# A change to a kernel

A Trainium2 kernel in raw Bass. Each change is traced through the code before it is run; then its result is given, and at the end why.

## The inputs

From the reference program:

~~~python
D_MODEL = 1024
BATCH = 1
SEQ = 512
DEPTH = 2
MLA_HEADS = 8
MLA_NOPE = 64
MLA_ROPE = 32
MLA_V = 64
Q_LORA = 256
KV_LORA = 256
DIFF_HEADS = 4
DIFF_D = 64
D_FF = 4 * D_MODEL
MLA_WIDTH = MLA_HEADS * MLA_V
DIFF_WIDTH = DIFF_HEADS * 2 * DIFF_D
D_MIX = MLA_WIDTH + DIFF_WIDTH
OFF_CQ = 0
OFF_CKV = OFF_CQ + Q_LORA
OFF_KR = OFF_CKV + KV_LORA
OFF_DQ = OFF_KR + MLA_ROPE
OFF_DK = OFF_DQ + DIFF_HEADS * 2 * DIFF_D
OFF_DV = OFF_DK + DIFF_HEADS * 2 * DIFF_D
P_IN = OFF_DV + DIFF_HEADS * 2 * DIFF_D
Q_BLOCK = 128
ROPE_THETA = 10000.0
EPS = 1e-6
SUBLN_EPS = 1e-5
kernel_name = "hybrid_mla_diffattn_alibi_encoder"
_drawn_inputs = setup_inputs
def setup_inputs(seed: int = 0) -> dict:
    key = jax.random.key(seed)
    ks = jax.random.split(key, 18)
    f32 = jnp.float32
    L = DEPTH
    def w(k, shape, fan_in):
        return jax.random.normal(k, shape, f32) * (fan_in ** -0.5)
    def gain(k, shape):
        return 1.0 + 0.01 * jax.random.normal(k, shape, f32)
    return {
        "x": jax.random.normal(ks[0], (BATCH, SEQ, D_MODEL), f32),
        "w_in": w(ks[1], (L, D_MODEL, P_IN), D_MODEL),
        "g_mix": gain(ks[2], (L, D_MODEL)),
        "g_q": gain(ks[3], (L, Q_LORA)),
        "g_kv": gain(ks[4], (L, KV_LORA)),
        "w_uq": w(ks[5], (L, Q_LORA, MLA_HEADS * (MLA_NOPE + MLA_ROPE)), Q_LORA),
        "w_ukv": w(ks[6], (L, KV_LORA, MLA_HEADS * (MLA_NOPE + MLA_V)), KV_LORA),
        "lam_q1": 0.1 * jax.random.normal(ks[7], (L, DIFF_D), f32),
        "lam_k1": 0.1 * jax.random.normal(ks[8], (L, DIFF_D), f32),
        "lam_q2": 0.1 * jax.random.normal(ks[9], (L, DIFF_D), f32),
        "lam_k2": 0.1 * jax.random.normal(ks[10], (L, DIFF_D), f32),
        "g_sub": gain(ks[11], (L, 2 * DIFF_D)),
        "w_out": w(ks[12], (L, D_MIX, D_MODEL), D_MIX),
        "g_mlp": gain(ks[13], (L, D_MODEL)),
        "w_up": w(ks[14], (L, D_MODEL, D_FF), D_MODEL),
        "w_down": w(ks[15], (L, D_FF, D_MODEL), D_FF),
        "g_final": gain(ks[16], (D_MODEL,)),
    }
def setup_inputs(seed=0):
    import zlib
    import numpy as np
    out = dict(_drawn_inputs(seed))
    spreads = {}
    factors = {'g_mix': 5.301,
     'g_q': 8.0,
     'g_kv': 8.0,
     'lam_q2': 4.606,
     'g_sub': 26.975,
     'g_mlp': 5.051,
     'g_final': 32.244}
    for name, (base, spread) in spreads.items():
        noise = np.random.default_rng([zlib.crc32(name.encode()), seed]).standard_normal(out[name].shape)
        drawn = base * np.exp(spread * noise) if base else spread * noise
        out[name] = __import__('jax').numpy.asarray(drawn.astype(out[name].dtype))
    for name, factor in factors.items():
        out[name] = (out[name] * factor).astype(out[name].dtype)
    return out
~~~

## The kernel

This version passes the check below. Parts that the changes do not touch are left out, as marked.

~~~python
import math
from contextlib import ExitStack
import concourse.bass as bass
from concourse import mybir
F32 = mybir.dt.float32
F32R = mybir.dt.float32r
ALU = mybir.AluOpType
ACT = mybir.ActivationFunctionType
AX_X = mybir.AxisListType.X
P = 128
SEQ, D_MODEL, DEPTH = 512, 1024, 2
KD = D_MODEL // P
TT = SEQ // P
MLA_HEADS, NOPE, ROPE, MLA_V = 8, 64, 32, 64
LORA = 256
KC = LORA // P
DIFF_HEADS, DIFF_D = 4, 64
D_FF = 4 * D_MODEL
QK = NOPE + ROPE
# ... lines 20 to 25 left out
EPS, SUBLN_EPS = 1e-6, 1e-5
ROPE_THETA = 10000.0
FC = 4
CHUNKS = D_FF // (FC * P)
BLK = 1024
NEGD = SEQ + (TT - 1) * P
C_TABQ, C_TABK, C_NEGD = 0, SEQ, 2 * SEQ
C_SIGN = C_NEGD + NEGD
C_INIT = C_SIGN + DEPTH
C_GSC = C_INIT + DEPTH
C_W = C_GSC + DEPTH
G_MIX, G_MLP = 0, DEPTH * KD
G_FINAL = 2 * DEPTH * KD
G_Q = G_FINAL + KD
G_KV = G_Q + DEPTH * KC
G_SUB = G_KV + DEPTH * KC
G_ROWS = G_SUB + DEPTH
# ... lines 43 to 45 left out
STEPS = DSTEPS + MSTEPS
LATENT_USES = ["cq0", "cq1", "ckv0", "ckv1", "kr"]
HEAD_USES = [f"{d}{g}" for g in range(DIFF_HEADS) for d in ("dk", "dq")]
FIRST_USES = HEAD_USES[:4]
# ... lines 50 to 53 left out
        for use in (f"dk{g}", f"dq{g}"):
# ... lines 55 to 57 left out
    for n, use in enumerate(("q0", "kp0", "v0", "v1", "v2", "q1", "v3")):
# ... lines 59 to 74 left out
FILL_USES = [u for n in range(STEPS) for u in ended(n)]
LAST_Q = f"q{MLA_HEADS - 1}"
HALVES = list(range(KD // 2, KD)) + list(range(KD // 2))
OUTM_USES = [f"outm{j}" for j in HALVES]
# ... lines 79 to 85 left out
MLP_USES = [f"{kind}{c}_{i}" for kind, c in mlp_order() for i in range(FC if kind == "up" else KD)]
EARLY_USES = LATENT_USES + FIRST_USES + FILL_USES
# ... lines 88 to 94 stand in the diff
BANK_USES = [0] * 4
for u in USES:
    NTH[u] = BANK_USES[BANK[u]]
    BANK_USES[BANK[u]] += 1
MISC = ["mix_c", "mix_b", "q_c", "q_b", "kv_c", "kv_b"]
# ... lines 100 to 102 left out
MISC_AT = {m: k for k, m in enumerate(MISC)}
BLOCKS = [(u, 0) for u in LATENT_USES] + [("dv", b) for b in range(TT)] + [(u, 0) for u in HEAD_USES]
# ... lines 105 to 108 left out
BLOCK_AT = {b: k for k, b in enumerate(BLOCKS)}
NBLK = len(BLOCKS)
STAGES = 2
RING = 4
SLOTS = RING + 1
OUTD_AT, OUTM_AT = BLOCK_AT[("outd", 0)], BLOCK_AT[("outm", 2)]
SLOT = [b % RING if b < OUTD_AT else
# ... lines 116 to 122 left out
    before = [a for a in range(b) if slots[a] == slots[b]]
# ... lines 124 to 127 left out
def trunk(nc, x, w_in, g_mix, g_q, g_kv, w_uq, w_ukv, lam_q1, lam_k1, lam_q2, lam_k2,
          g_sub, w_out, g_mlp, w_up, w_down, g_final, cst, out):
    at_byte = [16512]
    def place(name, shape, dt, at=None):
        size = 4 * int(math.prod(shape[1:]))
        if at is None:
            at = at_byte[0]
            at_byte[0] += -(-size // 32) * 32
        return nc.alloc_sbuf_tensor_at(name, shape, dt, offset=at)
# ... lines 137 to 139 left out
    region = at_byte[0]
# ... lines 141 to 147 left out
    kb = 1024
    v_pack = place("v_pack", [P, TT, MLA_HEADS, 2, MLA_V], F32R, region - 24 * kb)
    q_pack = place("q_pack", [P, 2, 2, SEQ], F32R, region + 16 * kb)
    k_pack = place("k_pack", [P, 4, 2, SEQ], F32R, region + 24 * kb)
# ... lines 152 to 157 stand in the diff
    stage = place("stage", [P, STAGES, BLK], F32)
    w_at = at_byte[0]
    w_hi = place("w_hi", [P, SLOTS, BLK], F32R)
# ... lines 161 to 163 left out
    scratch = at_byte[0] - 16 * kb
# ... lines 165 to 170 left out
    tmp_y = place("tmp_y", [P, 2, SEQ], F32)
    rb = place("rb", [P, SEQ], F32)
    krf = place("krf", [P, SEQ], F32)
    consts = place("consts", [P, C_W], F32)
    ident = place("ident", [P, P], F32)
    ones = place("ones", [P, P], F32)
# ... lines 177 to 179 left out
    rs = place("rs", [P, TT], F32)
    rs_mix = place("rs_mix", [P, TT], F32)
    g_rows = place("g_rows", [P, P], F32, region + 16 * kb)
    g_cols = place("g_cols", [P, G_ROWS], F32)
    gsl = place("gsl", [P, DEPTH], F32)
    lam_r = place("lam_r", [4, 2, DIFF_D], F32, region + 17 * kb)
    lam_s = place("lam_s", [4, 4], F32)
    lam_b = place("lam_b", [P, DEPTH], F32)
# ... lines 188 to 190 left out
    tabq = consts[:, C_TABQ:C_TABQ + SEQ]
    tabk = consts[:, C_TABK:C_TABK + SEQ]
    sign = consts[0:4, C_SIGN:C_SIGN + DEPTH]
# ... lines 194 to 199 stand in the diff
            per_layer[id(sem)] = per
            counters.append(sem)
            return sem
        def once(name):
            return ctx.enter_context(nc.semaphore(name))
        stage_full = [once(f"stage_full{s}") for s in range(STAGES)]
        w_hi_made, w_lo_made = counter("w_hi_made", NBLK), counter("w_lo_made", NBLK)
        proj_done = counter("proj_done", len(USES))
        bank_free = [counter(f"bank{b}_free", BANK_USES[b]) for b in range(4)]
        misc_done, misc_free = counter("misc_done", len(MISC)), counter("misc_free", len(MISC))
        u_hi_made, u_lo_made = counter("u_hi_made", 2 * KD), counter("u_lo_made", 2 * KD)
        sq_ready, ss_acc = counter("sq_ready", 2 * KD + 2 * KC), counter("ss_acc", 2 * KD + 2 * KC)
        pow_done, diag_ready = counter("pow_done", 4 + DIFF_HEADS), counter("diag_ready", 4 + DIFF_HEADS)
# ... lines 213 to 223 left out
        tr_done, pt_hi_made, pt_lo_made = (counter(n, STEPS) for n in ("tr_done", "pt_hi_made", "pt_lo_made"))
        o_half = counter("o_half", MLA_HEADS)
# ... lines 226 to 235 stand in the diff
            return bank_free[BANK[use]]
        def read_out(l, use):
            return freed(use), val(freed(use), l, NTH[use] + 1)
        def taken(l, use):
            return freed(use), val(freed(use), l, NTH[use])
        def stream_ready(l, j):
            return read_out(l - 1, f"down{CHUNKS - 1}_{j}")
# ... lines 243 to 300 left out
        block = ctx.enter_context(nc.Block())
        @block.sync
# ... lines 303 to 313 stand in the diff
                    dst = stage[:, s, :]
                    if name == "dv":
# ... lines 316 to 333 left out
                    else:
# ... lines 335 to 337 left out
                            base = {"cq": OFF_CQ, "ckv": OFF_CKV, "dk": OFF_DK, "dq": OFF_DQ}[name[:-1]]
                            w, c0 = w_in, base + int(name[-1]) * P
# ... lines 340 to 348 stand in the diff
            nc.gpsimd.memset(ones[:, :], 1.0).then_inc(consts_made, 1)
            nc.gpsimd.memset(mhalf[:, :], -0.5).then_inc(consts_made, 1)
# ... lines 351 to 356 stand in the diff
            for l in layers(pool):
                power(l, MISC_AT["mix_c"], 0, rs_mix)
                power(l, MISC_AT["q_c"], 1, rs)
                power(l, MISC_AT["kv_c"], 2, rs)
                for g in range(DIFF_HEADS):
                    power(l, MISC_AT[f"sub{g}_c"], 3 + g, rs)
                power(l, MISC_AT["mlp_c"], 3 + DIFF_HEADS, rs)
# ... lines 364 to 379 stand in the diff
                act.wait_ge(*block_used(l, previous(b)))
                hi, st, parts = block_parts(b)
                for d, f, n in parts:
                    last = nc.scalar.activation(hi(w_hi, s)[:, :, d:d + n], st(r)[:, :, f:f + n], ACT.Copy)
                last.then_inc(w_hi_made, 1)
            def square(l, n, src):
                act.wait_ge(ss_acc, val(ss_acc, l, n - 1))
# ... lines 387 to 392 left out
            def t1(l, i):
                act.wait_ge(coef_ready, val(coef_ready, l, i + 1))
                t = 2 * (i % 3) + 1
                nc.scalar.activation(e_slot(t), e_slot(t), ACT.Copy, scale=coefs[:, t:t + 1]).then_inc(t1_ready, 1)
# ... lines 397 to 418 left out
            def gen(l, use):
# ... lines 420 to 425 left out
                elif use[0] == "v":
                    tt = int(use[1:])
# ... lines 428 to 430 left out
                elif use[0] == "k":
# ... lines 432 to 434 left out
                    if j == 1:
                        act.wait_ge(misc_done, val(misc_done, l, MISC_AT[f"pv{DIFF_HEADS - 1}"] + 1))
# ... lines 437 to 440 left out
                elif use[0] == "q":
# ... lines 442 to 444 left out
                    nc.scalar.activation(q_tile(hd)[0], tmp_y[0:QK, 0, :], ACT.Copy).then_inc(q_hi_made, 1)
            def pv_out(l, g):
                act.wait_ge(misc_done, val(misc_done, l, MISC_AT[f"pv{g}"] + 1))
                if g < DIFF_HEADS:
                    act.wait_ge(o_lo_made, val(o_lo_made, l, g))
                    nc.scalar.activation(tmp_s[:, 0, :], MISC_BANK[:, :], ACT.Copy)
                    nc.scalar.activation(tmp_s[:, 1, :], MISC_BANK[:, :], ACT.Square).then_inc(misc_free, 1)
                else:
                    act.wait_ge(misc_free, val(misc_free, l, MISC_AT[f"pv{g}"]))
                    nc.scalar.activation(tmp_s[0:MLA_V, 1, :], MISC_BANK[MLA_V:P, :], ACT.Copy).then_inc(o_half, 1)
            def o_split(l, n, t):
                if n < DIFF_HEADS:
                    act.wait_ge(misc_free, val(misc_free, l, MISC_AT[f"sub{n}_b"] + 1))
# ... lines 458 to 464 stand in the diff
                for j in range(KD):
                    act.wait_ge(*stream_ready(l, j))
                    if j == 0:
                        act.wait_ge(proj_done, val(proj_done, l - 1, USE[f"up{CHUNKS - 1}_{FC - 1}"] + 1))
# ... lines 469 to 474 stand in the diff
                        act.wait_ge(proj_done, val(proj_done, l, USE[use] + 1))
                        nc.scalar.activation(krf[0:2 * ROPE, :], bank[BANK[use]][2 * ROPE:4 * ROPE, :], ACT.Copy
                                             ).then_inc(kr_half, 1)
                    else:
                        act.wait_ge(*read_out(l, use))
# ... lines 480 to 487 stand in the diff
                    act.wait_ge(dv_done, val(dv_done, l, TT))
                    nc.scalar.activation(dv_hi[:, tt, :], DV_BANKS[tt][:, :], ACT.Copy, scale=rs_mix[:, tt:tt + 1]
                                         ).then_inc(dv_hi_made, 1)
                for use in FIRST_USES:
# ... lines 492 to 537 left out
                for j in HALVES[KD // 2:]:
                    act.wait_ge(proj_done, val(proj_done, l, USE[OUTM_USES[-1]] + 1))
# ... lines 540 to 543 left out
                for kind, c in mlp_order():
                    for i in range(FC):
# ... lines 546 to 550 left out
                        if kind == "up":
                            act.wait_ge(hid_f, val(hid_f, l, f + 1))
                            if i == 0:
                                if c >= 2:
                                    act.wait_ge(proj_done, val(proj_done, l, USE[f"down{c - 2}_{KD - 1}"] + 1))
                            nc.scalar.activation(hid_hi[:, c % 2, i, :], tmp_y[:, 1, :], ACT.Copy).then_inc(hid_hi_made, 1)
                            f += 1
# ... lines 558 to 563 stand in the diff
            def link(l, ins):
                chain[0] += 1
                ins.then_inc(chain_done, 1)
                dve.wait_ge(chain_done, val(chain_done, l, chain[0]))
            def split(l, b):
                s, r = SLOT[b], STAGE[b]
                dve.wait_ge(w_hi_made, val(w_hi_made, l, b + 1))
                if BLOCKS[b][0] == "kr":
                    dve.wait_ge(*block_used(l, previous(b)))
                hi, st, parts = block_parts(b)
                for d, f, n in parts:
                    dst = (hi(w_hi, s)[:, :, 2 * ROPE + d:2 * ROPE + d + n] if BLOCKS[b][0] == "kr"
                           else hi(w_lo, s)[:, :, d:d + n])
                    last = nc.vector.tensor_tensor(dst, st(r)[:, :, f:f + n],
                                                   hi(w_hi, s)[:, :, d:d + n].bitcast(F32), ALU.subtract)
                last.then_inc(w_lo_made, 1)
            def add_square(l, n, first):
                dve.wait_ge(sq_ready, val(sq_ready, l, n + 1))
                if first:
                    nc.vector.tensor_copy(ss[:, :], tmp_s[:, n % 2, :]).then_inc(ss_acc, 1)
                else:
                    dve.wait_ge(ss_acc, val(ss_acc, l, n))
                    nc.vector.tensor_tensor(ss[:, :], ss[:, :], tmp_s[:, n % 2, :], ALU.add).then_inc(ss_acc, 1)
            def stat_col(l, m, count, eps):
                dve.wait_ge(misc_done, val(misc_done, l, m + 1))
                nc.vector.tensor_scalar(rc[:, :], MISC_BANK[:, 0:TT], 1.0 / count, eps, ALU.mult, ALU.add
                                        ).then_inc(misc_free, 1)
            def stat_diag(l, k, src):
                dve.wait_ge(pow_done, val(pow_done, l, k + 1))
                for tt in range(TT):
                    last = nc.vector.tensor_scalar(diag[:, tt, :], ident[:, :], src[:, tt:tt + 1], None, ALU.mult)
                last.then_inc(diag_ready, 1)
            def stat_row(l, m, dst):
                dve.wait_ge(misc_done, val(misc_done, l, m + 1))
                nc.vector.tensor_copy(dst, MISC_BANK[:, :]).then_inc(misc_free, 1)
                dve.wait_ge(misc_free, val(misc_free, l, m + 1))
# ... lines 600 to 659 left out
            def gen_low(l, use):
# ... lines 661 to 667 left out
                elif use[0] == "v":
                    tt = int(use[1:])
# ... lines 670 to 680 left out
                elif use[0] == "q":
                    hd = int(use[1:])
                    dve.wait_ge(q_hi_made, val(q_hi_made, l, hd + 1))
                    nc.vector.tensor_tensor(q_tile(hd)[1], tmp_y[0:QK, 0, :], q_tile(hd)[0].bitcast(F32), ALU.subtract).then_inc(q_lo_made, 1)
# ... lines 685 to 688 left out
            def pv_out(l, g):
# ... lines 690 to 693 left out
                nc.vector.tensor_tensor(tmp_s[p:p + MLA_V, 0, :], MISC_BANK[0:MLA_V, :], tmp_s[0:MLA_V, 1, :], ALU.add
                                        ).then_inc(misc_free, 1)
            def stream_low(l, k, j):
                dve.wait_ge(u_hi_made, val(u_hi_made, l, KD + k + 1))
# ... lines 698 to 723 stand in the diff
                    dve.wait_ge(u_hi_made, val(u_hi_made, l, j + 1))
                    nc.vector.scalar_tensor_tensor(out=u_low(j), in0=h[:, j, :], scalar=cols(g_cols, G_MIX + j, l, KD),
# ... lines 726 to 731 stand in the diff
                for k, use in enumerate(LATENT_USES):
                    b = bank[BANK[use]]
                    dve.wait_ge(proj_done, val(proj_done, l, USE[use] + 1))
                    if use != "kr":
                        nc.vector.tensor_tensor(e_t[:, k, :], b[:, :], rb[:, :], ALU.mult).then_inc(freed(use), 1)
                        if use == "cq1":
# ... lines 738 to 743 stand in the diff
                                                ).then_inc(freed(use), 1)
                        dve.wait_ge(*read_out(l, use))
                        link(l, nc.vector.tensor_tensor(krf[0:2 * ROPE, :], krf[0:2 * ROPE, :], ck[0:2 * ROPE, :], ALU.mult))
# ... lines 747 to 777 stand in the diff
                for tt in range(TT):
                    dve.wait_ge(dv_hi_made, val(dv_hi_made, l, tt + 1))
                    nc.vector.scalar_tensor_tensor(out=dv_lo[:, tt, :], in0=DV_BANKS[tt][:, :], scalar=rs_mix[:, tt:tt + 1],
                                                   in1=dv_hi[:, tt, :].bitcast(F32), op0=ALU.mult, op1=ALU.subtract
                                                   ).then_inc(dv_lo_made, 1)
# ... lines 783 to 788 stand in the diff
                        lo_pt(l, n - 3)
                    if 0 < n <= DSTEPS:
# ... lines 791 to 858 left out
                for kind, c in mlp_order():
                    for i in range(FC):
                        if kind == "up":
# ... lines 862 to 865 left out
                            dve.wait_ge(*read_out(l, use))
# ... lines 867 to 870 left out
                        else:
                            for j in (2 * i, 2 * i + 1):
                                use = f"down{c}_{j}"
                                dve.wait_ge(proj_done, val(proj_done, l, USE[use] + 1))
# ... lines 875 to 878 left out
                        elif l + 1 < DEPTH:
                            split(l + 1, b + RING - NBLK)
                        b += 1
                        if kind == "up":
                            dve.wait_ge(hid_hi_made, val(hid_hi_made, l, f))
                            nc.vector.tensor_tensor(hid_lo[:, c % 2, i, :], tmp_y[:, 1, :], hid_hi[:, c % 2, i, :].bitcast(F32),
                                                    ALU.subtract).then_inc(hid_lo_made, 1)
                assert chain[0] == CHAIN, chain[0]
# ... lines 887 to 907 stand in the diff
                for t, ((a_hi, a_lo), (b_hi, b_lo)) in enumerate(terms):
                    for m, (a, b) in enumerate(((a_hi, b_hi), (a_hi, b_lo), (a_lo, b_hi))):
                        mm = nc.tensor.matmul(acc, a, b, start=first and t == 0 and m == 0,
                                              stop=last and t == len(terms) - 1 and m == 2)
                return mm
            def wtile(s, k, w=P):
                return w_hi[:, s, k * w:(k + 1) * w], w_lo[:, s, k * w:(k + 1) * w]
            def u(k):
                return u_hi[:, k, :], u_low(k)
            def stat_c(l, m, src=None):
                pe.wait_ge(misc_free, val(misc_free, l, m))
                for tt in range(TT):
                    mm = nc.tensor.matmul(MISC_BANK[:, tt:tt + 1], (ss[:, tt * P:(tt + 1) * P] if src is None
                                                                   else src[:, tt * P:(tt + 1) * P]),
                                          ones[:, 0:1], start=True, stop=True)
                mm.then_inc(misc_done, 1)
            def stat_b(l, m, k):
                pe.wait_ge(diag_ready, val(diag_ready, l, k + 1))
                pe.wait_ge(misc_free, val(misc_free, l, m))
                nc.tensor.matmul(MISC_BANK[:, :], ones[:, :], diag.rearrange("p t c -> p (t c)"), start=True, stop=True
                                 ).then_inc(misc_done, 1)
# ... lines 929 to 949 left out
            def turn(l, n):
# ... lines 951 to 956 left out
                for kt in range(TT):
                    mm = nc.tensor.transpose(TR_BANKS[n % 2][:, kt * P:(kt + 1) * P], e_slot(t)[:, kt * P:(kt + 1) * P],
                                             ident[:, :])
                mm.then_inc(tr_done, 1)
            def values(l, g):
# ... lines 962 to 973 left out
                for kt in range(TT):
                    for pt in (pt_hi, pt_lo):
                        mm = nc.tensor.matmul(MISC_BANK[:, :], v_pack[:, kt, hd, :, :].rearrange("p a c -> p (a c)"),
# ... lines 977 to 980 left out
            def head_sum(l, use, part):
                high, low = block_ready(l, BLOCK_AT[(use, 0)])
                pe.wait_ge(*high)
                pe.wait_ge(*low)
                pe.wait_ge(*taken(l, use))
                for t in part:
                    mm = three(bank[BANK[use]][:, :], [(wtile(SLOT[BLOCK_AT[(use, 0)]], t), u(t))], t == 0, t == KD - 1)
                if part[-1] == KD - 1:
                    mm.then_inc(proj_done, 1)
            def out_sum(l, use, part):
# ... lines 991 to 996 left out
                for t in part:
# ... lines 998 to 1000 left out
                    mm = three(bank[BANK[use]][:, :], [(w, o_tile(n))], t == 0, t == TT - 1)
                if part[-1] == TT - 1:
                    mm.then_inc(proj_done, 1)
            def latent_sum(l, use):
                pe.wait_ge(*taken(l, use))
                acc = bank[BANK[use]][:, :]
                i = int(use.lstrip("vqkp"))
                terms = []
                for k in range(KC):
# ... lines 1010 to 1017 left out
                    wv = [t[:, s, :] for t in (w_hi, w_lo)]
                    if use[0] == "k":
                        terms.append((tuple(w[:, i * P:(i + 1) * P] for w in wv), (c_hi[:, KC + k, :], c_lo[:, KC + k, :])))
                    else:
                        terms.append((tuple(c[:, KC + k, i * P:(i + 1) * P] for c in (c_hi, c_lo)),
# ... lines 1023 to 1071 stand in the diff
                    s = SLOT[BLOCK_AT[("dv", b)]]
                    for tt in range(TT):
                        for k in range(2):
                            kk = 2 * b + k
                            mm = three(DV_BANKS[tt][:, :], [((u(kk)[0][:, tt * P:(tt + 1) * P],
                                                              u(kk)[1][:, tt * P:(tt + 1) * P]),
# ... lines 1078 to 1090 stand in the diff
                    if n + 2 < DSTEPS:
                        scores_diff(l, n + 2, 0)
# ... lines 1093 to 1124 left out
                def up_sum(l, c, i, part):
# ... lines 1126 to 1130 left out
                    for k in part:
                        if c == 0:
                            pe.wait_ge(u_lo_made, val(u_lo_made, l, KD + k + 1))
                        mm = three(bank[BANK[use]][:, :], [(wtile(SLOT[BLOCK_AT[(f"up{c}", i)]], HALVES[k]), u(HALVES[k]))],
# ... lines 1135 to 1139 left out
                for i in range(FC - 1):
                    up_sum(l, 0, i, range(KD // 2, KD))
                    if i == 0:
                        pe.wait_ge(ss_acc, val(ss_acc, l, 2 * KD + 2 * KC))
# ... lines 1144 to 1147 left out
                for kind, c in mlp_order()[1:]:
                    for i in range(FC):
# ... lines 1150 to 1154 left out
                        pe.wait_ge(w_hi_made, val(w_hi_made, l, BLOCK_AT[key] + 1))
                        pe.wait_ge(w_lo_made, val(w_lo_made, l, BLOCK_AT[key] + 1))
                        for j in range(2):
                            use = f"down{c}_{2 * i + j}"
                            pe.wait_ge(*taken(l, use))
                            for t in range(FC):
                                if i == 0 and j == 0:
                                    pe.wait_ge(hid_lo_made, val(hid_lo_made, l, c * FC + t + 1))
                                w = tuple(x[:, s, t * 256 + j * P:t * 256 + (j + 1) * P] for x in (w_hi, w_lo))
# ... lines 1164 to 1181 stand in the diff
        "g_sub", "w_out", "g_mlp", "w_up", "w_down", "g_final"]
def shape_constants(np):
# ... lines 1184 to 1189 left out
    scale = f(QK ** -0.5)
# ... lines 1191 to 1219 left out
~~~

## The check

Each version is built for the chip and then run in the instruction-level simulator with its race detector on. The run must end, and the outputs must be finite and agree with the reference within bounds. A version can fail by a data race, a semaphore race, a deadlock, NaN or inf, wrong values, a read of memory that it has not written, or a refusal by the build. The simulator fills memory that was never written with NaN and refuses most reads of bytes that still belong to an earlier tile.

## Change 1, to the kernel above

~~~diff
--- before.py
+++ after.py
@@ -88,7 +88,7 @@
 USES = EARLY_USES + OUTM_USES + MLP_USES
 USE = {u: k for k, u in enumerate(USES)}
 BANK = {}
-for names, banks in ((EARLY_USES, (0, 1)), (OUTM_USES + MLP_USES, (0, 1, 2, 3))):
+for names, banks in ((LATENT_USES, (0, 1, 2, 3)), (FIRST_USES + FILL_USES, (1, 0)), (OUTM_USES + MLP_USES, (0, 1, 2, 3))):
     for k, u in enumerate(names):
         BANK[u] = banks[k % len(banks)]
 NTH = {}
@@ -152,6 +152,7 @@
     hid_hi = place("hid_hi", [P, 2, FC, SEQ], F32R, region + 16 * kb)
     hid_lo = place("hid_lo", [P, 2, FC, SEQ], F32R, region + 32 * kb)
     xin = place("xin", [P, TT, D_MODEL], F32, region)
+    gh = place("gh", [P, KD, SEQ], F32, region - 32 * kb)
     yout = place("yout", [P, TT, D_MODEL], F32, region + 32 * kb)
     c_hi = place("c_hi", [P, 2 * KC, SEQ], F32R)
     c_lo = place("c_lo", [P, 2 * KC, SEQ], F32R)
@@ -194,6 +195,7 @@
     with ExitStack() as ctx:
         bank = [ctx.enter_context(nc.psum_tensor(f"bank{b}", [P, SEQ], F32)) for b in range(8)]
         MISC_BANK, SC_BANKS, TR_BANKS, DV_BANKS = bank[5], bank[2:5], bank[6:8], [bank[2], bank[3], bank[6], bank[7]]
+        Y_BANKS = ([bank[b] for b in (4, 6, 7, 0)], [bank[b] for b in (1, 2, 3, 5)])
         per_layer, counters = {}, []
         def counter(name, per):
             sem = ctx.enter_context(nc.semaphore(name))
@@ -226,10 +228,11 @@
         o_hi_made, o_lo_made = counter("o_hi_made", KD), counter("o_lo_made", KD)
         hid_f, hid_hi_made, hid_lo_made = (counter(n, CHUNKS * FC) for n in ("hid_f", "hid_hi_made", "hid_lo_made"))
         chain_done = counter("chain_done", CHAIN)
-        c_in, x_in, g_in, consts_made = once("c_in"), once("x_in"), once("g_in"), once("consts_made")
+        x_in = [once(f"x_in{j}") for j in range(KD // 2)]
+        c_in, g_in, lam_in, consts_made = once("c_in"), once("g_in"), once("lam_in"), once("consts_made")
         xt_done, gt_done, gt_copied = once("xt_done"), once("gt_done"), once("gt_copied")
         lam_e, lam_m, lam_done = once("lam_e"), once("lam_m"), once("lam_done")
-        y_ready, yt_done, y_copied, y_out = once("y_ready"), once("yt_done"), once("y_copied"), once("y_out")
+        gh_made, yt_done, y_left, y_right, y_out = (once(n) for n in ("gh_made", "yt_done", "y_left", "y_right", "y_out"))
         def val(sem, l, k):
             return (l + 1) * per_layer[id(sem)] + k
         def freed(use):
@@ -303,11 +306,13 @@
         def _(sp):
             for sem in counters:
                 sp.sem_inc(sem, per_layer[id(sem)] - (2 if any(sem is f for f in bank_free[0:4]) else 0))
-            for j in range(2):
-                sp.dma_start(xin[:, :, j * SEQ:(j + 1) * SEQ],
-                             x[0].rearrange("(t p) d -> p t d", p=P)[:, :, j * SEQ:(j + 1) * SEQ]).then_inc(x_in, 16)
+            for j in range(KD // 2):
+                sp.dma_start(xin[:, :, j * 2 * P:(j + 1) * 2 * P],
+                             x[0].rearrange("(t p) d -> p t d", p=P)[:, :, j * 2 * P:(j + 1) * 2 * P]).then_inc(x_in[j], 16)
             for l in layers(sp):
                 for b, (name, i) in enumerate(BLOCKS):
+                    if l == 0 and b == 2:
+                        sp.dma_start(consts[:, :], cst).then_inc(c_in, 16)
                     s, last = STAGE[b], previous(b, STAGE)
                     sp.wait_ge(w_hi_made, val(w_hi_made, l, last + 1))
                     sp.wait_ge(w_lo_made, val(w_lo_made, l, last + 1))
@@ -340,9 +345,11 @@
                         src = w[l].rearrange("(k p) m -> p k m", p=P)[:, :, c0:c0 + P]
                         dst = dst.rearrange("p (k m) -> p k m", k=KD)
                     sp.dma_start(dst, src).then_inc(stage_full[s], 16)
-            sp.wait_ge(y_copied, KD)
-            sp.dma_start(out[0].rearrange("(t p) d -> p t d", p=P), yout[:, :, :]).then_inc(y_out, 16)
-            sp.wait_ge(y_out, 16)
+            for tt in range(TT):
+                sp.wait_ge(y_left, tt + 1)
+                sp.wait_ge(y_right, tt + 1)
+                sp.dma_start(out[0, tt * P:(tt + 1) * P, :], yout[:, tt, :]).then_inc(y_out, 16)
+            sp.wait_ge(y_out, 16 * TT)
         @block.gpsimd
         def _(pool):
             nc.gpsimd.memset(ident[:, :], 0.0).then_inc(consts_made, 1)
@@ -351,6 +358,9 @@
             pool.wait_ge(consts_made, 3)
             nc.gpsimd.affine_select(out=ident[:, :], in_=ident[:, :], compare_op=ALU.not_equal, fill=1.0,
                                     base=0, pattern=[[-1, P]], channel_multiplier=1).then_inc(consts_made, 1)
+            for side, (a, b) in enumerate(((lam_q1, lam_q2), (lam_k1, lam_k2))):
+                pool.dma_start(lam_r[0:2, side, :], a).then_inc(lam_in, 16)
+                pool.dma_start(lam_r[2:4, side, :], b).then_inc(lam_in, 16)
             def power(l, m, k, dst):
                 pool.wait_ge(misc_free, val(misc_free, l, m + 1))
                 nc.gpsimd.tensor_tensor(dst[:, :], rc[:, :], mhalf[:, :], ALU.pow).then_inc(pow_done, 1)
@@ -364,16 +374,10 @@
             power(DEPTH, 0, 0, rs)
         @block.scalar
         def _(act):
-            act.dma_start(consts[:, :], cst).then_inc(c_in, 16)
             for w, r0, n in ((g_mix, G_MIX, DEPTH * KD), (g_mlp, G_MLP, DEPTH * KD), (g_q, G_Q, DEPTH * KC),
                              (g_kv, G_KV, DEPTH * KC), (g_sub, G_SUB, DEPTH)):
                 act.dma_start(g_rows[r0:r0 + n, :], w.rearrange("l (t p) -> (l t) p", p=P)).then_inc(g_in, 16)
             act.dma_start(g_rows[G_FINAL:G_FINAL + KD, :], g_final.rearrange("(t p) -> t p", p=P)).then_inc(g_in, 16)
-            for side, (a, b) in enumerate(((lam_q1, lam_q2), (lam_k1, lam_k2))):
-                act.dma_start(lam_r[0:2, side, :], a).then_inc(g_in, 16)
-                act.dma_start(lam_r[2:4, side, :], b).then_inc(g_in, 16)
-            act.wait_ge(lam_e, 1)
-            nc.scalar.activation(lam_s[:, 1:2], lam_s[:, 0:1], ACT.Exp).then_inc(lam_e, 1)
             def split(l, b):
                 s, r = SLOT[b], STAGE[b]
                 act.wait_ge(*staged(l, b))
@@ -458,7 +462,10 @@
                 else:
                     act.wait_ge(misc_free, val(misc_free, l, MISC_AT[f"pv{2 * n - DIFF_HEADS + 1}"] + 1))
                 nc.scalar.activation(t[0], tmp_s[:, 0, :], ACT.Copy).then_inc(o_hi_made, 1)
-            for b in range(RING):
+            for j in range(1, KD, 2):
+                act.wait_ge(xt_done, j + 1)
+                nc.scalar.activation(h[:, j, :], bank[j % 4][:, :], ACT.Copy).then_inc(bank_free[j % 4], 1)
+            for b in range(2):
                 split(0, b)
             act.wait_ge(gt_copied, 1)
             for l in layers(act):
@@ -469,6 +476,11 @@
                     nc.scalar.activation(u_hi[:, j, :], h[:, j, :], ACT.Copy, scale=cols(g_cols, G_MIX + j, l, KD)
                                          ).then_inc(u_hi_made, 1)
                     square(l, j, h[:, j, :])
+                if l == 0:
+                    for b in range(2, RING):
+                        split(0, b)
+                    act.wait_ge(lam_e, 1)
+                    nc.scalar.activation(lam_s[:, 1:2], lam_s[:, 0:1], ACT.Exp).then_inc(lam_e, 1)
                 for k, use in enumerate(LATENT_USES):
                     split(l, k + RING)
                     if use == "kr":
@@ -480,8 +492,8 @@
                         square(l, KD + k, e_t[:, k, :])
                 for b in range(TT):
                     split(l, BLOCK_AT[("dv", b)] + RING)
-                    if b in (1, 2):
-                        for i in (0, 1) if b == 1 else (2, 3):
+                    if b in (2, 3):
+                        for i in (0, 1) if b == 2 else (2, 3):
                             act.wait_ge(c_ready, val(c_ready, l, i + 1))
                             nc.scalar.activation(c_hi[:, i, :], e_t[:, i, :], ACT.Copy).then_inc(c_hi_made, 1)
                 for tt in range(TT):
@@ -558,6 +570,13 @@
             for j in range(KD):
                 act.wait_ge(*stream_ready(DEPTH, j))
                 square(DEPTH, j, h[:, j, :])
+                nc.scalar.activation(gh[:, j, :], h[:, j, :], ACT.Copy, scale=g_cols[:, G_FINAL + j:G_FINAL + j + 1]
+                                     ).then_inc(gh_made, 1)
+            act.wait_ge(pow_done, val(pow_done, DEPTH, 1))
+            for tt in range(TT):
+                act.wait_ge(yt_done, tt + 1)
+                nc.scalar.activation(yout[:, tt, D_MODEL // 2:], Y_BANKS[1][tt][:, :], ACT.Copy, scale=rs[:, tt:tt + 1]
+                                     ).then_inc(y_right, 1)
         @block.vector
         def _(dve):
             chain = [0]
@@ -698,26 +717,17 @@
                 nc.vector.scalar_tensor_tensor(out=u_low(j), in0=h[:, j, :], scalar=cols(g_cols, G_MLP + j, l, KD),
                                                in1=u_hi[:, j, :].bitcast(F32), op0=ALU.mult, op1=ALU.subtract
                                                ).then_inc(u_lo_made, 1)
-            for j in range(KD):
+            for j in range(0, KD, 2):
                 dve.wait_ge(xt_done, j + 1)
                 nc.vector.tensor_copy(h[:, j, :], bank[j % 4][:, :]).then_inc(bank_free[j % 4], 1)
                 if j == 0:
                     dve.wait_ge(gt_done, 1)
                     nc.vector.tensor_copy(g_cols[:, :], bank[6][:, 0:G_ROWS]).then_inc(gt_copied, 1)
-            dve.wait_ge(g_in, 160)
+            dve.wait_ge(lam_in, 64)
             nc.vector.tensor_tensor_reduce(lam_r[:, 0, :], lam_r[:, 0, :], lam_r[:, 1, :], 1.0, 0.0, ALU.mult, ALU.add,
                                            lam_s[:, 0:1]).then_inc(lam_e, 1)
-            for b in range(RING):
+            for b in range(2):
                 split(0, b)
-            dve.wait_ge(c_in, 16)
-            dve.wait_ge(lam_e, 2)
-            nc.vector.tensor_scalar(lam_s[:, 2:2 + DEPTH], sign, lam_s[:, 1:2], None, ALU.mult).then_inc(lam_m, 1)
-            dve.wait_ge(lam_m, 2)
-            nc.vector.tensor_tensor(lam_b[:, :], bank[7][:, 0:DEPTH], consts[:, C_INIT:C_INIT + DEPTH], ALU.add
-                                    ).then_inc(lam_done, 1)
-            nc.vector.tensor_tensor(gsl[:, :], g_cols[:, G_SUB:G_SUB + DEPTH], consts[:, C_GSC:C_GSC + DEPTH], ALU.mult
-                                    ).then_inc(lam_done, 1)
-            dve.wait_ge(lam_done, 2)
             for l in layers(dve):
                 chain[0] = 0
                 for j in range(KD):
@@ -726,6 +736,9 @@
                                                    in1=u_hi[:, j, :].bitcast(F32), op0=ALU.mult, op1=ALU.subtract
                                                    ).then_inc(u_lo_made, 1)
                     add_square(l, j, j == 0)
+                if l == 0:
+                    for b in range(2, RING):
+                        split(0, b)
                 stat_col(l, MISC_AT["mix_c"], D_MODEL, EPS)
                 stat_diag(l, 0, rs_mix)
                 stat_row(l, MISC_AT["mix_b"], rb[:, :])
@@ -738,6 +751,15 @@
                             add_square(l, KD, True)
                             add_square(l, KD + 1, False)
                     else:
+                        stat_col(l, MISC_AT["q_c"], LORA, EPS)
+                        add_square(l, KD + 2, True)
+                        add_square(l, KD + 3, False)
+                        stat_diag(l, 1, rs)
+                        if l == 0:
+                            dve.wait_ge(c_in, 16)
+                            dve.wait_ge(lam_e, 2)
+                            nc.vector.tensor_scalar(lam_s[:, 2:2 + DEPTH], sign, lam_s[:, 1:2], None, ALU.mult
+                                                    ).then_inc(lam_m, 1)
                         link(l, nc.vector.tensor_tensor(ck[0:2 * ROPE, :], tabk[0:2 * ROPE, :], rb[0:2 * ROPE, :], ALU.mult))
                         dve.wait_ge(kr_half, val(kr_half, l, 1))
                         nc.vector.tensor_tensor(krf[0:2 * ROPE, :], b[0:2 * ROPE, :], krf[0:2 * ROPE, :], ALU.add
@@ -747,31 +769,25 @@
                         link(l, nc.vector.tensor_copy(ck[0:ROPE, :], krf[ROPE:2 * ROPE, :]))
                         nc.vector.tensor_tensor(krf[NOPE:QK, :], krf[0:ROPE, :], ck[0:ROPE, :], ALU.add
                                                 ).then_inc(kr_ready, 1)
-                    if use == "ckv1":
-                        stat_col(l, MISC_AT["q_c"], LORA, EPS)
-                        add_square(l, KD + 2, True)
-                        add_square(l, KD + 3, False)
-                        stat_diag(l, 1, rs)
                     split(l, k + RING)
                 for b in range(TT):
-                    if b == 0:
+                    if b == 1:
                         stat_row(l, MISC_AT["q_b"], rb_c[:, :])
                         for t in range(KC):
                             nc.vector.scalar_tensor_tensor(out=e_t[:, t, :], in0=e_t[:, t, :],
                                                            scalar=cols(g_cols, G_Q + t, l, KC), in1=rb_c[:, :],
                                                            op0=ALU.mult, op1=ALU.mult).then_inc(c_ready, 1)
-                    if b == 1:
                         stat_col(l, MISC_AT["kv_c"], LORA, EPS)
                         stat_diag(l, 2, rs)
-                    if b == 2:
+                    if b == 3:
                         stat_row(l, MISC_AT["kv_b"], rb_c[:, :])
                         for t in range(KC, 2 * KC):
                             nc.vector.scalar_tensor_tensor(out=e_t[:, t, :], in0=e_t[:, t, :],
                                                            scalar=cols(g_cols, G_KV + t - KC, l, KC), in1=rb_c[:, :],
                                                            op0=ALU.mult, op1=ALU.mult).then_inc(c_ready, 1)
                     split(l, BLOCK_AT[("dv", b)] + RING)
-                    if b in (1, 2):
-                        for t in (0, 1) if b == 1 else (2, 3):
+                    if b in (2, 3):
+                        for t in (0, 1) if b == 2 else (2, 3):
                             dve.wait_ge(c_hi_made, val(c_hi_made, l, t + 1))
                             nc.vector.tensor_tensor(c_lo[:, t, :], e_t[:, t, :], c_hi[:, t, :].bitcast(F32), ALU.subtract
                                                     ).then_inc(c_lo_made, 1)
@@ -783,6 +799,13 @@
                 for use in FIRST_USES:
                     gen(l, use)
                     gen_low(l, use)
+                if l == 0:
+                    dve.wait_ge(lam_m, 2)
+                    nc.vector.tensor_tensor(lam_b[:, :], bank[7][:, 0:DEPTH], consts[:, C_INIT:C_INIT + DEPTH], ALU.add
+                                            ).then_inc(lam_done, 1)
+                    nc.vector.tensor_tensor(gsl[:, :], g_cols[:, G_SUB:G_SUB + DEPTH], consts[:, C_GSC:C_GSC + DEPTH], ALU.mult
+                                            ).then_inc(lam_done, 1)
+                    dve.wait_ge(lam_done, 2)
                 for n in range(STEPS + 5):
                     read_pt, last_tile = 3 <= n < STEPS + 3, (n - 3) % TT == TT - 1
                     if read_pt and last_tile:
@@ -887,21 +910,11 @@
             for j in range(KD):
                 add_square(DEPTH, j, j == 0)
             stat_col(DEPTH, 0, D_MODEL, EPS)
-            stat_diag(DEPTH, 0, rs)
-            stat_row(DEPTH, 1, rb[:, :])
-            for j in range(KD):
-                if j >= 2:
-                    dve.wait_ge(yt_done, j - 1)
-                nc.vector.scalar_tensor_tensor(out=tmp_y[:, j % 2, :], in0=h[:, j, :],
-                                               scalar=g_cols[:, G_FINAL + j:G_FINAL + j + 1],
-                                               in1=rb[:, :], op0=ALU.mult, op1=ALU.mult).then_inc(y_ready, 1)
-                if j:
-                    dve.wait_ge(yt_done, j)
-                    nc.vector.tensor_copy(yout[:, :, (j - 1) * P:j * P], bank[(j - 1) % 4].rearrange("p (t c) -> p t c", t=TT)
-                                          ).then_inc(y_copied, 1)
-            dve.wait_ge(yt_done, KD)
-            nc.vector.tensor_copy(yout[:, :, (KD - 1) * P:], bank[(KD - 1) % 4].rearrange("p (t c) -> p t c", t=TT)
-                                  ).then_inc(y_copied, 1)
+            dve.wait_ge(pow_done, val(pow_done, DEPTH, 1))
+            for tt in range(TT):
+                dve.wait_ge(yt_done, tt + 1)
+                nc.vector.tensor_scalar(yout[:, tt, 0:D_MODEL // 2], Y_BANKS[0][tt][:, :], rs[:, tt:tt + 1], None, ALU.mult
+                                        ).then_inc(y_left, 1)
         @block.tensor
         def _(pe):
             def three(acc, terms, first, last):
@@ -1023,49 +1036,44 @@
                                       tuple(w[:, MLA_HEADS * NOPE:] for w in wv)))
                 three(acc, terms, True, True).then_inc(proj_done, 1)
             pe.wait_ge(consts_made, 4)
-            pe.wait_ge(g_in, 160)
+            pe.wait_ge(g_in, 96)
             nc.tensor.transpose(bank[6][:, 0:G_ROWS], g_rows[0:G_ROWS, :], ident[0:G_ROWS, 0:G_ROWS]).then_inc(gt_done, 1)
             for j in range(KD):
-                pe.wait_ge(x_in, 32)
+                pe.wait_ge(x_in[j // 2], 16)
                 if j >= 4:
                     pe.wait_ge(bank_free[j % 4], val(bank_free[j % 4], -1, -1 + BANK_USES[j % 4]))
                 for tt in range(TT):
                     mm = nc.tensor.transpose(bank[j % 4][:, tt * P:(tt + 1) * P], xin[:, tt, j * P:(j + 1) * P], ident[:, :])
                 mm.then_inc(xt_done, 1)
-            pe.wait_ge(lam_m, 1)
-            nc.tensor.matmul(bank[7][:, 0:DEPTH], ones[0:4, :], lam_s[:, 2:2 + DEPTH], start=True, stop=True
-                             ).then_inc(lam_m, 1)
             for l in layers(pe):
-                for k, use in enumerate(LATENT_USES):
+                for use in ("cq0", "cq1"):
                     pe.wait_ge(w_hi_made, val(w_hi_made, l, BLOCK_AT[(use, 0)] + 1))
                     pe.wait_ge(w_lo_made, val(w_lo_made, l, BLOCK_AT[(use, 0)] + 1))
                     pe.wait_ge(*taken(l, use))
-                    acc = bank[BANK[use]][:, :]
-                    s = SLOT[k]
-                    if use == "kr":
-                        for t in range(KD):
-                            for m in range(2):
-                                mm = nc.tensor.matmul(acc, w_hi[:, s, t * P:(t + 1) * P], u(t)[m],
-                                                      start=(t == 0 and m == 0), stop=(t == KD - 1 and m == 1))
-                    else:
-                        for t in range(KD):
-                            if k == 0:
-                                pe.wait_ge(u_lo_made, val(u_lo_made, l, t + 1))
-                            mm = three(acc, [(wtile(s, t), u(t))], t == 0, t == KD - 1)
-                    mm.then_inc(proj_done, 1)
-                    if use == "cq0":
-                        pe.wait_ge(ss_acc, val(ss_acc, l, KD))
-                        stat_c(l, MISC_AT["mix_c"])
-                    if use == "cq1":
-                        stat_b(l, MISC_AT["mix_b"], 0)
-                    if use == "ckv1":
-                        pe.wait_ge(ss_acc, val(ss_acc, l, KD + 2))
-                        stat_c(l, MISC_AT["q_c"])
-                    if use == "kr":
-                        stat_b(l, MISC_AT["q_b"], 1)
+                for t in range(KD):
+                    pe.wait_ge(u_lo_made, val(u_lo_made, l, t + 1))
+                    for use in ("cq0", "cq1"):
+                        mm = three(bank[BANK[use]][:, :], [(wtile(SLOT[BLOCK_AT[(use, 0)]], t), u(t))], t == 0, t == KD - 1)
+                        if t == KD - 1:
+                            mm.then_inc(proj_done, 1)
+                pe.wait_ge(ss_acc, val(ss_acc, l, KD))
+                stat_c(l, MISC_AT["mix_c"])
+                head_sum(l, "ckv0", range(KD))
+                stat_b(l, MISC_AT["mix_b"], 0)
+                head_sum(l, "ckv1", range(KD))
+                pe.wait_ge(w_hi_made, val(w_hi_made, l, BLOCK_AT[("kr", 0)] + 1))
+                pe.wait_ge(w_lo_made, val(w_lo_made, l, BLOCK_AT[("kr", 0)] + 1))
+                pe.wait_ge(*taken(l, "kr"))
+                for t in range(KD):
+                    for m in range(2):
+                        mm = nc.tensor.matmul(bank[BANK["kr"]][:, :], w_hi[:, SLOT[BLOCK_AT[("kr", 0)]], t * P:(t + 1) * P],
+                                              u(t)[m], start=(t == 0 and m == 0), stop=(t == KD - 1 and m == 1))
+                mm.then_inc(proj_done, 1)
+                pe.wait_ge(ss_acc, val(ss_acc, l, KD + 2))
+                stat_c(l, MISC_AT["q_c"])
                 pe.wait_ge(pt_lo_made, val(pt_lo_made, l, 0))
-                for b in range(2, 4):
-                    pe.wait_ge(bank_free[b], val(bank_free[b], l, 0))
+                pe.wait_ge(*read_out(l, "ckv0"))
+                pe.wait_ge(*read_out(l, "ckv1"))
                 for b in range(TT):
                     pe.wait_ge(w_hi_made, val(w_hi_made, l, BLOCK_AT[("dv", b)] + 1))
                     pe.wait_ge(w_lo_made, val(w_lo_made, l, BLOCK_AT[("dv", b)] + 1))
@@ -1078,13 +1086,18 @@
                                                              wtile(s, k, SEQ))], kk == 0, kk == KD - 1)
                     mm.then_inc(dv_done, 1)
                     if b == 0:
+                        stat_b(l, MISC_AT["q_b"], 1)
                         pe.wait_ge(ss_acc, val(ss_acc, l, KD + 4))
                         stat_c(l, MISC_AT["kv_c"])
-                    if b == 1:
+                    if b == 2:
                         stat_b(l, MISC_AT["kv_b"], 2)
                 for use in FIRST_USES:
                     head_sum(l, use, range(KD))
                 pe.wait_ge(dv_lo_made, val(dv_lo_made, l, TT))
+                if l == 0:
+                    pe.wait_ge(lam_m, 1)
+                    nc.tensor.matmul(bank[7][:, 0:DEPTH], ones[0:4, :], lam_s[:, 2:2 + DEPTH], start=True, stop=True
+                                     ).then_inc(lam_m, 1)
                 for m in range(4):
                     scores_diff(l, m // 2, m % 2)
                 for n in range(STEPS + 1):
@@ -1164,18 +1177,20 @@
                                 mm = three(bank[BANK[use]][:, :], [(w, (hid_hi[:, c % 2, t, :], hid_lo[:, c % 2, t, :]))],
                                            t == 0, t == FC - 1)
                             mm.then_inc(proj_done, 1)
+            for b in range(4):
+                pe.wait_ge(bank_free[b], val(bank_free[b], DEPTH, 0))
+            for j in range(KD // 2):
+                pe.wait_ge(gh_made, j + 1)
+                for tt in range(TT):
+                    nc.tensor.transpose(Y_BANKS[0][tt][:, j * P:(j + 1) * P], gh[:, j, tt * P:(tt + 1) * P], ident[:, :])
             pe.wait_ge(ss_acc, val(ss_acc, DEPTH, KD))
             stat_c(DEPTH, 0)
-            stat_b(DEPTH, 1, 0)
-            for j in range(KD):
-                pe.wait_ge(y_ready, j + 1)
-                if j < 4:
-                    pe.wait_ge(bank_free[j], val(bank_free[j], DEPTH, 0))
-                else:
-                    pe.wait_ge(y_copied, j - 3)
-                for tt in range(TT):
-                    mm = nc.tensor.transpose(bank[j % 4][:, tt * P:(tt + 1) * P], tmp_y[:, j % 2, tt * P:(tt + 1) * P],
-                                             ident[:, :])
+            pe.wait_ge(misc_free, val(misc_free, DEPTH, 1))
+            pe.wait_ge(gh_made, KD)
+            for tt in range(TT):
+                for j in range(KD // 2):
+                    mm = nc.tensor.transpose(Y_BANKS[1][tt][:, j * P:(j + 1) * P],
+                                             gh[:, KD // 2 + j, tt * P:(tt + 1) * P], ident[:, :])
                 mm.then_inc(yt_done, 1)
 OUT_SPLITS = dict(zip((19, 29, 37, 39, 41, 43, 45, 48), range(OUTD_AT, OUTM_AT + TT)))
 _INS = ["x", "w_in", "g_mix", "g_q", "g_kv", "w_uq", "w_ukv", "lam_q1", "lam_k1", "lam_q2", "lam_k2",
~~~

### Trace

1. The hunks in order.
- Bank map: latents over banks 0-3; FIRST and FILL uses over (1, 0).
- `gh`, 16 KiB, placed at `region - 32 * kb`.
- `Y_BANKS` = (4,6,7,0) and (1,2,3,5).
- Semaphores: four `x_in`, `lam_in`, `gh_made`, `y_left`, `y_right`.
- SP: four x loads, consts load at block 2, four output stores.
- Pool: the lam loads. ACT: those and consts removed; odd `h` copies; splits 2 and 3 and the Exp moved; c_hi moved to b = 2, 3; `gh` and right half of `yout`.
- DVE: even copies, lam work spread out, q and kv statistics moved later, left half of `yout`.
- PE: cq0 and cq1 interleaved, statistics and lam matmul moved, new final transposes.

2. Bank counts. Latents give cq0:0, cq1:1, ckv0:2, ckv1:3, kr:0. FIRST gives dk0:1, dq0:0, dk1:1, dq1:0, the same parity as the old alternation. kr has `NTH` 1 in bank 0, so `taken` waits for DVE's cq0 read; dk0 has 1 in bank 1 (cq1 read); dq0 has 2 (kr read). All are freed by DVE before its FIRST gens. The OUTM and MLP uses still end with down j in bank j%4, two per bank: the last eight of 104 if the order is the printed one.

3. Input copies. SP starts each of banks 0-3 at `BANK_USES - 2`; eight copies add two each, reaching `BANK_USES`, which is `val(.,0,0)`. For j=4 PE wants `BANK_USES-1`, reached only after the j=0 copy. Banks 1 and 3 are freed only by ACT here, 0 and 2 only by DVE. Does DVE read ACT's `h[1]` unordered? ACT waits `stream_ready` on its own increment, then raises `u_hi_made`, which DVE awaits. Ordered. x piece j//2 covers columns 256(j//2) to +255, so tile j lies inside the piece awaited.

4. Gains and lam. Six loads give `g_in` 96; four give `lam_in` 64. `lam_r` at region+17 KiB clears `xin` (region to +16) and `g_rows` (512 bytes from +16). DVE waits 64, reduces, `lam_e` 1; ACT waits 1, Exp, 2; DVE waits 2. ACT no longer waits `lam_e` before `u_hi`. Could `u_hi` overlap `xin`? ACT's j=7 copy waited `xt_done` 8, so `xin` is finished anyway. Whether anything early covers `lam_r` lies in left-out placements; `q_pack` and `hid_hi` cover it, and both are written far later than DVE's reduce.

5. Startup loop for deadlock. Splits 0 and 1 come on both engines before the u loop; SP's block 2 needs block 0 split, which holds. Splits 2 and 3 follow the u loop on both engines, before `stat_col` mix_c. PE interleaves cq0 and cq1 with `u_lo_made` t+1; `proj_done` rises cq0 then cq1, matching `USE`. Then mix_c; ckv0 needs block 2, present; mix_b needs diag 0, made by DVE before its `stat_row`. No cycle. consts: first DVE use here is `sign`, then `tabk`, both after `c_in` 16, which SP issues at block 2.

6. The kr trip. PE kr needs block 4: DVE splits it at the end of k=0, with slot 0 released by cq0. PE then does `stat_c` q_c with `ss_acc` KD+2 (DVE at cq1) and misc index 2 freed by mix_b's row. DVE at kr: `stat_col` q_c, then adds KD+2 and KD+3. Is `ss` overwritten while PE reads it? `stat_col` waits that matmul's `misc_done`, so no. ACT's squares KD+2 and KD+3 precede its kr trip; KD+3 needs `ss_acc` KD+2, already made. ACT's split 8 waits for kr's matmuls, which need nothing of it.

7. dv trips. PE waits for ckv0 and ckv1 read out, so banks 2 and 3 are empty. b=0: dv0, then q_b needing diag 1, made by DVE in kr. DVE b=0 splits block 9 after dv0. PE's kv_c needs misc 4, from DVE's q_b row at b=1; DVE then takes kv_c, diag 2 and split 10, which needs dv1, and PE does dv1 right after kv_c. b=2: PE kv_b after dv2; DVE splits 11, then uses c_hi 0 and 1, which ACT makes after its own split 11. b=3: kv_b row, split 12 after dv3. Block 8 for dv3 was split at DVE's k=4. No cycle. `rc` and `rs` reuse: `pow_done` 2 precedes the next `rc` write, and `rs` is rewritten only after DVE's diag 1 and kv_c.

8. Lam matmul into bank 7. PE first waits `dv_lo_made` TT, so the dv bank has been read by ACT and DVE. It waits `lam_m` 1 from kr; DVE waits 2 after the FIRST gens, whose projections precede the matmul on PE. Can `turn(l, 1)` overwrite bank 7 before DVE reads `lam_b`? Its waits are left out, but `t1` waits `coef_ready`, and no printed line makes coefficients before the step loop, which follows `lam_done` 2. Nothing printed breaks this order.

9. `gh`. `v_pack` spans region-24 to -8 KiB, so the 32 KiB below region cannot hold the live `h` across layers; `gh` therefore falls on transient storage such as `u_hi`. Does a PE reader remain? ACT's j waits the last chunk's down j to be read out, and PE issues that after every up sum. The Trainium skill states matmuls complete in program order. The overwrite is ordered.

10. Final transposes. PE waits banks 0-3 at `val(.,DEPTH,0)` = 3·`BANK_USES`, which startup plus two layers supplies exactly. Y0 uses 4, 6, 7, 0; attention readers of 4, 6, 7 finished before the MLP. `gh_made` 1-4 feeds Y0. `stat_c` uses bank 5; Y1's tt=3 also uses bank 5, after `misc_free` 1 from `stat_col`. A transpose overwrites, as the Trainium skill's PSUM page states, so packing four 128-column pieces into a bank is sound.

11. Evacuation. `yt_done` tt+1 follows all Y0 and Y1[tt]. DVE reads 4,6,7,0 while ACT reads 1,2,3,5 and PE writes the next Y1 bank: at tt=0 DVE 4, ACT 1, PE 2; at tt=3 DVE 0, ACT 5. Never the same bank, so the collision rule of the Trainium skill is kept. Both wait `pow_done` 1 for `rs`. Tokens lie on partitions, so a per-partition scale by `rs` is right, and the gain was applied in `gh` before transposing. `yout` over `hid_lo` is written after PE's last down sum. SP waits both halves, then 64 on `y_out`.

12. Forecast: each new edge closes on printed lines. The riskiest new access is the lam matmul and its DVE read in bank 7, closed before by `dv_lo_made` TT and after by the coefficient dependence. A remaining doubt is unseen aliasing around `lam_r` and `gh`. A pass is expected.

Verdict before the run: it passes the check (chance of passing: 80 in 100).

### Result

The version passed the check.

## Why change 1 passed

A near version failed with a semaphore race:

~~~text
SemaphoreRace: PE (I-5531) waits for semaphore $153 x_in >= 16, which can be met by SP (I-153) (incremented it to 16) and also by SP (I-156) (incremented it to 64): on hardware the wait may pass after either.
~~~

From that version to this one (the hunks that bear on the fault; 4 others are left out):

~~~diff
--- before.py
+++ after.py
@@ -229,5 +229,6 @@
         hid_f, hid_hi_made, hid_lo_made = (counter(n, CHUNKS * FC) for n in ("hid_f", "hid_hi_made", "hid_lo_made"))
         chain_done = counter("chain_done", CHAIN)
-        c_in, x_in, g_in, consts_made = once("c_in"), once("x_in"), once("g_in"), once("consts_made")
+        x_in = [once(f"x_in{j}") for j in range(KD // 2)]
+        c_in, g_in, lam_in, consts_made = once("c_in"), once("g_in"), once("lam_in"), once("consts_made")
         xt_done, gt_done, gt_copied = once("xt_done"), once("gt_done"), once("gt_copied")
         lam_e, lam_m, lam_done = once("lam_e"), once("lam_m"), once("lam_done")
@@ -308,5 +309,5 @@
             for j in range(KD // 2):
                 sp.dma_start(xin[:, :, j * 2 * P:(j + 1) * 2 * P],
-                             x[0].rearrange("(t p) d -> p t d", p=P)[:, :, j * 2 * P:(j + 1) * 2 * P]).then_inc(x_in, 16)
+                             x[0].rearrange("(t p) d -> p t d", p=P)[:, :, j * 2 * P:(j + 1) * 2 * P]).then_inc(x_in[j], 16)
             for l in layers(sp):
                 for b, (name, i) in enumerate(BLOCKS):
@@ -1036,8 +1037,8 @@
                 three(acc, terms, True, True).then_inc(proj_done, 1)
             pe.wait_ge(consts_made, 4)
-            pe.wait_ge(g_in, 160)
+            pe.wait_ge(g_in, 96)
             nc.tensor.transpose(bank[6][:, 0:G_ROWS], g_rows[0:G_ROWS, :], ident[0:G_ROWS, 0:G_ROWS]).then_inc(gt_done, 1)
             for j in range(KD):
-                pe.wait_ge(x_in, 16 * (j // 2 + 1))
+                pe.wait_ge(x_in[j // 2], 16)
                 if j >= 4:
                     pe.wait_ge(bank_free[j % 4], val(bank_free[j % 4], -1, -1 + BANK_USES[j % 4]))
~~~

The near version broke at the input load. The passing kernel issued two x loads on one `x_in`, and PE waited `pe.wait_ge(x_in, 32)`, the sum of both. No partial sum of two increments of 16 meets that wait, so sharing was harmless there.

Change 1 cuts the load into four, so that PE can start on the first piece. The near version kept one semaphore and waited `16 * (j // 2 + 1)`, that is 16, 32, 48 and 64. The message reports the first of these: the wait for 16 can be met by SP (I-153) and also by SP (I-156). These are likely the first and the last x load.

The Trainium skill's DMA page gives the rule behind it: a load's 16 increments come from up to 16 engines that finish independently. With several loads in flight on one semaphore, later loads' early increments can therefore fill the count before the first load has landed. It asks for one semaphore per in-flight slot.

The passing version does that: `x_in = [once(f"x_in{j}") for j in range(KD // 2)]`, `.then_inc(x_in[j], 16)` and `pe.wait_ge(x_in[j // 2], 16)`. Each semaphore has one producer, and 16 is its full count. Corruption of the near version on a chip is not run; nor is this version on a chip.

The trace in hindsight. The forecast was right, but the deciding risk was only half met. Step 3 shows that "tile j lies inside the piece awaited", and step 1 lists four `x_in`. No step asks what four loads on a single semaphore would do.

Step 12 is false in "each new edge closes on printed lines": step 4 itself leaves aliasing around `lam_r` to left-out placements.

Step 10 stretches its source in "A transpose overwrites": the PSUM page says so for 1- and 2-byte elements, while these are F32. Its note on four packed transposes does support the packing.

Steps 8 and 9 lean on unseen lines: the coefficient order, and `gh` lying on `u_hi`. Step 10's finished readers of banks 4, 6 and 7 do too. Step 2 speaks of a printed order of uses, but the body of `mlp_order` is left out, and "after every up sum" in step 9 rests on it too. The pass settles these for the simulator only.

To carry over. When a load is split so that a consumer can start on the first piece, check whether a wait below the full sum shares its semaphore with other loads in flight; each piece waited on separately needs its own semaphore, unless the increments that its wait does not count are ordered after that wait or after the increments it counts.
